# A change to a kernel

A Trainium2 kernel in raw Bass. Each change is traced through the code before it is run; then its result is given, and at the end why.

## The inputs

From the reference program:

~~~python
D_MODEL = 1024
BATCH = 1
SEQ = 1024
DEPTH = 1
N_MIXERS = 3
CONF_CONV_WIDTH = 31
POOL_WINDOWS = (2, 4, 8, 16)
POOL_GROUPS = len(POOL_WINDOWS)
POOL_GROUP_DIM = D_MODEL // POOL_GROUPS
SHORT_CONV_WIDTH = 3
FFN_CONV_WIDTH = 3
D_FF = 2816
RMS_EPS = 1e-6
LN_EPS = 1e-5
N_A = (DEPTH + N_MIXERS - 1) // N_MIXERS
N_B = (DEPTH + N_MIXERS - 2) // N_MIXERS
N_C = (DEPTH + N_MIXERS - 3) // N_MIXERS
GRID_W = 64
CTX_LEN = 256
D_HYENA = 512
HYENA_ORDER = 2
FILTER_EMB = 33
FILTER_WIDTH = 64
FILTER_TARGET = 1e-2
FAST_DECAY_PCT = 0.3
SLOW_DECAY_PCT = 1.5
N_HEADS = 4
HEAD_DIM = 64
D_ATTN = N_HEADS * 2 * HEAD_DIM
ROPE_BASE = 10000.0
Q_BLOCK = 128
D_FF_2 = ((8 * D_MODEL + 3 * 256 - 1) // (3 * 256)) * 256
EPS = 1e-6
OFF_Q = (HYENA_ORDER + 1) * D_HYENA
OFF_K = OFF_Q + D_ATTN
OFF_V = OFF_K + D_ATTN
OFF_G = OFF_V + D_ATTN
N_COLS = OFF_G + 2 * D_MODEL
_drawn_inputs = setup_inputs
def setup_inputs(seed=0):
    out = dict(first_inputs(seed))
    for name, value in second_inputs(seed + 1).items():
        if name != "x":
            out[name + "_2"] = value
    return out
def setup_inputs(seed=0):
    import zlib
    import numpy as np
    out = dict(_drawn_inputs(seed))
    spreads = {}
    factors = {'norm_pre_mix': 3.341,
     'norm_post_mix': 3.104,
     'norm_post_ffn': 3.889,
     'a_pw1_b': 7.538,
     'a_dw_b': 4.524,
     'a_ln_g': 2.956,
     'a_ln_b': 8.0,
     'a_pw2_b': 4.796,
     'f_dw_b': 6.905,
     'b_ada_2': 3.563,
     'g_mix_pre_2': 2.903,
     'g_mix_post_2': 4.299,
     'g_ffn_pre_2': 2.918,
     'g_ffn_post_2': 4.327,
     'hy_conv_b_2': 8.0,
     'hy_f_freq_2': 8.0,
     'lambda_q1_2': 4.681,
     'lambda_k1_2': 55.733,
     'att_subln_g_2': 36.738,
     'lambda_q2_2': 8.0,
     'lambda_k2_2': 8.0}
    for name, (base, spread) in spreads.items():
        noise = np.random.default_rng([zlib.crc32(name.encode()), seed]).standard_normal(out[name].shape)
        drawn = base * np.exp(spread * noise) if base else spread * noise
        out[name] = __import__('jax').numpy.asarray(drawn.astype(out[name].dtype))
    for name, factor in factors.items():
        out[name] = (out[name] * factor).astype(out[name].dtype)
    return out
~~~

## The kernel

This version passes the check below. Parts that the changes do not touch are left out, as marked.

~~~python
import math
from contextlib import ExitStack
import numpy as np
import concourse.bass as bass
from concourse import mybir
F32 = mybir.dt.float32
F32R = mybir.dt.float32r
ALU = mybir.AluOpType
ACT = mybir.ActivationFunctionType
AX = mybir.AxisListType
T = 1024
D = 1024
ND = 8
NCTX = 256
FF = 22
# ... lines 16 to 18 left out
TAPS = 31
# ... lines 20 to 36 left out
SLOT = 1024
NSLOT = 34
EXTRA = 256
# ... lines 40 to 48 stand in the diff
def u_at(i):
    return NSLOT * SLOT + EXTRA - (ND - i) * 1056
assert all(u_at(i) >= (26 + i) * SLOT for i in range(ND))
# ... lines 52 to 63 left out
class Marks:
# ... lines 65 to 72 left out
    def to(self, name, *key):
        return self._mark(name, key, 1)
    def land(self, name, *key):
        return self._mark(name, key, 16)
    def at(self, name, *key):
        return self.sems.get(STAGE_OF.get(name, name)), (self.known[(name, *key)] if self.sems else 0)
# ... lines 79 to 83 left out
    def wait_ge(self, sem, value):
        if sem is not None and value > self.seen.get(sem.name, 0):
            self.eng.wait_ge(sem, value)
            self.seen[sem.name] = value
class Counted:
    def then_inc(self, sem, by):
        return self
# ... lines 91 to 95 left out
class Ring:
    def __init__(self, n):
        self.n, self.uses, self.place = n, [], {}
    def take(self, key, *free):
        self.place[key] = len(self.uses)
        self.uses.append(free)
    def slot(self, *key):
        return self.place[key] % self.n
    def free(self, *key):
        at = self.place[key] - self.n
        return self.uses[at] if at >= 0 else ()
# ... lines 107 to 127 left out
    return out + list(mods)
OTHER = other_steps()
# ... lines 130 to 136 stand in the diff
    done = 0
    for c, fs in enumerate(CHUNKS):
        upto = min(fs[-1] + 2, FF)
        while done < upto:
# ... lines 141 to 144 left out
class Kernel:
# ... lines 146 to 148 left out
        self.W, self.weights = {}, []
        self.acc, self.tmp, self.aux = Ring(3), Ring(NTMP), (Ring(1), Ring(1))
# ... lines 151 to 155 left out
        for j, (_, _, split) in enumerate(self.weights):
# ... lines 157 to 159 left out
    def at(self, *event):
        return self.marks.at(*event)
    def to(self, *event):
        return self.marks.to(*event)
    def land(self, *event):
        return self.marks.land(*event)
    def F(self, s, n=1024, off=0):
        return self.m.mf[:, int(s * SLOT) + off:int(s * SLOT) + off + n]
    def R(self, s, n=1024, off=0):
        return self.m.mr[:, int(s * SLOT) + off:int(s * SLOT) + off + n]
    def V(self, name, i=0, n=1):
# ... lines 171 to 176 stand in the diff
        i = self.acc.slot(*key)
        return self.m.ps[:, 1024 * i:1024 * i + 1024]
    def TMP(self, *key):
        i = self.tmp.slot(*key)
        return self.m.tmp[:, SLOT * i:SLOT * i + SLOT]
    def AUX(self):
        return self.m.ps[:, 3072:4096]
    def RAWT(self, j):
        o = (j % RAW) * SLOT
        return self.m.raw[:, o:o + self.weights[j][1]]
    def WH(self, j):
        o = (j % HL) * SLOT
        return self.m.wh[:, o:o + self.weights[j][1]]
    def WL(self, j):
        o = (j % HL) * SLOT
# ... lines 192 to 197 stand in the diff
        return self.F(12 + 2 * part, 2048).rearrange("p (t c) -> p t c", c=512)
    def Z(self, hl, part):
        return self.R((16, 0)[hl] + 4 * part, 4096).rearrange("p (f c) -> p f c", c=512)
    def attention_places(self):
        mr, mf, ps = self.m.mr, self.m.mf, self.m.ps
# ... lines 203 to 208 left out
        at = 28 * SLOT
# ... lines 210 to 223 left out
    def weight(self, key, src, cols, split):
        self.W[key] = len(self.weights)
        self.weights.append((src, cols, split))
# ... lines 227 to 256 left out
        for step in ffn_steps():
# ... lines 258 to 274 left out
    def plan(self):
        d, acc, tmp = self.d, self.acc, self.tmp
# ... lines 277 to 281 left out
        self.aux[0].take(("cols", "x1"), ("sqrt", "n1"))
        self.mod_paired("m", 3)
# ... lines 284 to 290 stand in the diff
        for kind, s in OTHER:
            if kind != "f":
                self.mod_weights(kind, s)
                free = self.mod_free(kind, s)
                self.aux_take((kind, s), free, free)
# ... lines 296 to 307 stand in the diff
        self.aux_take(("mean",), [("mean",)], [("mean",)])
        for jb in (1, 2):
            self.mod_paired("a", jb)
        self.sums_plan("ln")
# ... lines 312 to 363 left out
        for f in range(24, 40):
            self.weight(("w_in", f), d["w_in"][f], 1024, "dve")
            acc.take(("w_in", f), ("gs", f))
# ... lines 367 to 379 stand in the diff
                    tmp.take(("is", o, tt), ("pmc", tt, 1))
                else:
                    tmp.take(("it", o, tt), ("ibut", o, tt, 1))
                    tmp.take(("is", o, tt), ("iturn", tt, 1))
# ... lines 384 to 431 left out
def tensor_program(e, k):
    w, m = Held(e), k.m
    ps, aux = m.ps, k.AUX()
    def product(j, kt, x, ready, outs, off=0, parts=None):
        wh, wl = k.WH(j), k.WL(j)
        for kk in range(kt):
            for event in ready(kk):
                w.wait_ge(*k.at(*event))
            a, b = off + 128 * kk, off + 128 * kk + 128
            hi, lo = x(kk)
            for t, (wt, xs) in enumerate(((wh, hi), (wh, lo), (wl, hi))):
                for n, out in enumerate(outs):
                    ins = e.matmul(out, wt[:, a:b], xs[n], start=kk == 0 and t == 0, stop=kk == kt - 1 and t == 2)
        return ins
# ... lines 446 to 453 left out
        for event in k.acc.free(*key):
# ... lines 455 to 465 left out
        for kk in range(kt):
# ... lines 467 to 480 left out
    def modulation(kind, jb, paired=True):
# ... lines 482 to 496 left out
    def modulation_turn(kind, jb, paired=True):
# ... lines 498 to 501 left out
        for i in range(4):
            ins = e.transpose(bank[:, 512 + i * rows:512 + (i + 1) * rows], m.row[0:rows, 128 * i:128 * i + 128],
                              m.ident[0:rows, 0:rows])
        ins.then_inc(*k.to("modT", kind, jb))
    def columns(src, first, last, *key):
        if first:
            hold_aux("cols", key[0], banks=(0,))
        for c in range(8):
            ins = e.matmul(ps[:, 3072 + c:3073 + c], src[:, 128 * c:128 * c + 128], m.ones[:, 0:1], start=first and c == 0,
                           stop=last and c == 7)
        ins.then_inc(*k.to("cols", *key))
    def spread(s, out, *key):
        t = k.TMP(*key)
        for n in range(2):
            w.wait_ge(*k.at("dg", s, 4 * n + 3))
            ins = e.matmul(out[:, 512 * n:512 * n + 512], m.ones[:, :], t[:, 512 * n:512 * n + 512], start=True, stop=True)
# ... lines 518 to 551 left out
        for step in ffn_steps():
# ... lines 553 to 562 left out
    def hidden_layer(layer):
# ... lines 564 to 568 left out
        else:
            w.wait_ge(*k.at("sin", 0))
            w.wait_ge(*k.at("fw2", 0))
            src, wt = m.mf[0:64, 25 * SLOT:26 * SLOT], m.fw[0:64, 64:128]
        for n in range(2):
            ins = e.matmul(aux[0:64, 512 * n:512 * n + 512], wt, src[:, 512 * n:512 * n + 512], start=True, stop=True)
        ins.then_inc(*k.to("hid", layer))
    def filter_step(s):
        o, step = s // 16, s % 16
        if step < 8:
            out = k.ACC("taps", o, step)
# ... lines 580 to 586 stand in the diff
                               m.mf[0:65, 3 * SLOT + c0:3 * SLOT + c0 + 512], start=True, stop=True)
            ins.then_inc(*k.to("taps", o, step))
            return
        kt, n = (step - 8) // 2, step % 2
        j = k.W["filt", o, kt, n]
        hold_weight(j)
        hold_acc("filt", o, kt, n)
# ... lines 594 to 600 stand in the diff
    hidden_layer(0)
    modulation("m", 2)
# ... lines 603 to 612 left out
    tiles_abreast([("pw1", n) for n in range(3)], 8, x, ready)
    for n in range(3, 2 * ND):
        tile(("pw1", n), 8, x, ready)
    turn = None
    for kind, s in OTHER:
# ... lines 618 to 620 left out
        if kind == "f":
            filter_step(s)
        else:
            modulation(kind, s, paired=False)
# ... lines 625 to 631 stand in the diff
    modulation("a", 1)
    modulation("a", 2)
    sum_columns("ln")
    hold_aux("spread", "ln")
# ... lines 636 to 649 left out
    def turned(f):
# ... lines 651 to 654 left out
        for b in range(2):
            hold_aux("turn", f, banks=(b,))
            for tt in range(4):
                ins = e.transpose(aux[:, 512 * b + 128 * tt:512 * b + 128 * tt + 128], (t, rev)[b][:, 128 * tt:128 * tt + 128],
                                  m.ident[:, :])
            ins.then_inc(*k.to("turn", f, b))
    tiles_abreast([("w_in", f) for f in range(3)], 8, x, ready)
    for f in range(12):
        if f >= 3:
            tile(("w_in", f), 8, x, ready)
# ... lines 665 to 675 left out
        product(j, 8, x, ready, halves(k.ACC("w_in", f))).then_inc(*k.to("tile" if f < 16 else "tilex", j))
# ... lines 677 to 681 left out
        tile(("w_in", f), 8, x, ready)
    for o in range(2):
        for ft in range(8):
# ... lines 685 to 687 left out
            for ab in range(2):
                src = ab if ft in EVEN else 1 - ab
                ins = product(j, 4, lambda kk: ([k.PM(0, src)[:, kk, :]], [k.PM(1, src)[:, kk, :]]),
# ... lines 691 to 693 left out
        for tt in range(4):
# ... lines 695 to 701 left out
                        [k.ACC("idft", o, tt)[:, 512 * b:512 * b + 512]]).then_inc(*k.to("tile", j))
# ... lines 703 to 723 left out
        for event in k.pt.free(*key):
# ... lines 725 to 743 left out
    def turn_weights(n, after):
# ... lines 745 to 747 left out
        for c in range(10):
            if c == 8:
                hold_po_of(after)
            ins = e.transpose(k.PT[:, 128 * c:128 * c + 128], ex[:, 128 * c:128 * c + 128], m.ident[:, :])
        ins.then_inc(*k.to("atturn", n))
    def values(n):
# ... lines 754 to 759 left out
        for event in k.po.free("po", n):
            w.wait_ge(*k.at(*event))
        for c in range(10):
            for t, (x, y) in enumerate(((0, 0), (0, 1), (1, 0))):
                ins = e.matmul(k.PO, k.vh[x][:, 128 * c:128 * c + 128], k.at_[y][:, c, :], start=c == 0 and t == 0,
                               stop=c == 9 and t == 2)
        ins.then_inc(*k.to("values", n))
    def head_columns(hd):
        hold_pt("cols", hd)
        w.wait_ge(*k.at("osq", hd))
        for c in range(8):
            ins = e.matmul(ps[:, 3072 + c:3073 + c], k.S(0)[:, 128 * c:128 * c + 128], m.ones[:, 0:1], start=c == 0, stop=c == 7)
        ins.then_inc(*k.to("ocols", hd))
    def head_spread(hd):
        hold_pt("spread", hd)
        t = k.TMP("diag", "o", hd)
        for n in range(2):
            w.wait_ge(*k.at("odg", hd, 4 * n + 3))
            ins = e.matmul(k.PT[:, 512 * n:512 * n + 512], m.ones[:, :], t[:, 512 * n:512 * n + 512], start=True, stop=True)
# ... lines 779 to 815 left out
def ring_free(s, i):
    for c, fs in enumerate(CHUNKS):
        if i - 5 in fs:
            return (s + "_dn", c, ND - 1)
# ... lines 820 to 831 stand in the diff
    split = 0
    def split_to(n):
        nonlocal split
        while split < min(n, len(k.weights)):
            j = split
            if k.weights[j][2]:
                w.wait_ge(*k.at(f"raw{j % RAW}", j))
                if k.slot_user[j] is not None:
                    w.wait_ge(*k.at("tile", k.slot_user[j]))
                e.copy(k.WH(j), k.RAWT(j)).then_inc(*k.to("whi", j))
            split += 1
    def hold_tmp(*key):
        for event in k.tmp.free(*key):
            w.wait_ge(*k.at(*event))
    row_before = None
    def modulation_row(kind, jb, paired=True):
# ... lines 848 to 858 left out
    def root(s, eps, event, scale=1.0):
# ... lines 860 to 867 left out
    def sum_square(s, i, src, event):
        w.wait_ge(*k.at(*event))
        hold_tmp("sum", s, i)
        e.activation(k.TMP("sum", s, i), src, ACT.Square).then_inc(*k.to("sumsq", s, i))
# ... lines 872 to 880 left out
    def abreast_weights(first):
        split_to(k.W[first] + 3)
        split_to(k.W[first] + 4)
# ... lines 884 to 907 left out
    def ffn(s, slots, out, ring_first, out_free, acc_free):
        abreast_weights((s + "_up", 0, 0))
        for step in ffn_steps():
            if step[0] == "up":
# ... lines 912 to 915 left out
                if s == "f":
                    for n in range(2):
# ... lines 918 to 920 left out
                        e.activation(k.TMP("cv", i, n), k.ACC(s + "_up", i, n), ACT.Identity, bias=k.V("fdb", f),
                                     scale=k.V("fdw", 3 * f + 2)).then_inc(*k.to("cvb", i, n))
# ... lines 923 to 937 left out
                e.copy(k.R(slots[0][i % 5]), src).then_inc(*k.to("uhi", s, i))
            else:
                _, c, i = step
                split_to(k.W[s + "_dn", c, i] + 3)
                if c == 0:
# ... lines 943 to 945 left out
                    e.copy(out(i), k.ACC(s + "_dn", c, i)).then_inc(*k.to("y", s, i))
                if c == len(CHUNKS) - 1:
                    output_square(s, i, out(i), ("yadd", s, c, i), acc_free)
    def hidden_sine(layer):
# ... lines 950 to 995 stand in the diff
        w.wait_ge(*k.at("tile", k.W["filt", o, kt, n]))
        hold_tmp("filt", o, kt, n)
        e.copy(k.TMP("filt", o, kt, n)[:, 0:512], k.ACC("filt", o, kt, n)[:, 0:512]).then_inc(*k.to("fcopy", o, kt, n))
    w.wait_ge(*k.at("eps", 1))
    w.wait_ge(*k.at("vec", 0))
    e.activation(k.COL("cact", 0, 8), k.V("c1", 0, 8), ACT.Silu).then_inc(*k.to("cact", 0))
    e.activation(k.COL("cact2", 0, 16), k.V("c2", 0, 16), ACT.Silu).then_inc(*k.to("cact", 1))
# ... lines 1003 to 1005 left out
    for i in range(ND):
# ... lines 1007 to 1009 left out
        e.activation(k.TMP("x1sq", i) if i else k.S(0), k.F(i), ACT.Square).then_inc(*k.to("x1sq", i))
    for jb in range(3):
        modulation_row("m", jb)
    root(("n1",), RMS_EPS, ("cols", "x1", 0))
    modulation_row("m", 3)
# ... lines 1015 to 1021 stand in the diff
            if 2 * i + n >= 3:
                split_to(k.W["pw1", 2 * i + n] + 3)
        w.wait_ge(*k.at("tile", k.W["pw1", 2 * i + 1]))
        hold_tmp("glu", i)
# ... lines 1026 to 1033 stand in the diff
            modulation_row(*row, paired=False)
            row = None
        if kind == "f":
            filter_step(s)
# ... lines 1038 to 1053 stand in the diff
    modulation_row("a", 2)
    for i in range(ND):
        t = k.TMP("ln", i)
        w.wait_ge(*k.at("lnmul", i))
        e.activation(t, t, ACT.Silu, bias=k.V("lnb", i)).then_inc(*k.to("lnsilu", i))
        w.wait_ge(*k.at("lnsilu", i))
        w.wait_ge(*k.at("tile", k.W["filt", 1, 3, 1]))
        e.copy(k.R(8 + i), t).then_inc(*k.to("lnhi", i))
# ... lines 1062 to 1069 left out
    def turned(f):
        b0 = aux[:, 0:512].rearrange("p (t c) -> p t c", c=128)
        b1 = aux[:, 512:1024].rearrange("p (t c) -> p t c", c=128)
# ... lines 1073 to 1129 left out
        for ft in range(8):
# ... lines 1131 to 1135 left out
        for tt in range(4):
# ... lines 1137 to 1221 left out
        e.activation(e0, e0, ACT.Copy, scale=k.STAT(n, 4)).then_inc(*k.to("atscale", n))
# ... lines 1223 to 1246 left out
def vector_program(e, k):
    w, m = Held(e), k.m
    aux = k.AUX()
    split = 0
    def split_to(n):
        nonlocal split
        while split < min(n, len(k.weights)):
            j = split
            if k.weights[j][2] == "dve":
                w.wait_ge(*k.at("whi", j))
                e.tensor_tensor(k.WL(j), k.RAWT(j), k.WH(j).bitcast(F32), ALU.subtract).then_inc(*k.to("wlo_dve", j))
            split += 1
    def hold_tmp(*key):
        for event in k.tmp.free(*key):
            w.wait_ge(*k.at(*event))
    def modulation_add(kind, jb, paired=True):
# ... lines 1263 to 1302 left out
    def norm(s, x, x_ready, shift, hi, lo, after=()):
# ... lines 1304 to 1306 left out
    def abreast_weights(first):
        split_to(k.W[first] + 3)
        split_to(k.W[first] + 4)
# ... lines 1310 to 1338 left out
        for step in ffn_steps():
# ... lines 1340 to 1382 left out
    def hidden_argument(layer):
# ... lines 1384 to 1386 left out
        e.tensor_scalar(arg, aux[0:64, :], m.fw[0:64, 128 + layer:129 + layer], m.fw[0:64, 130:131], ALU.add,
                        ALU.mult).then_inc(*k.to("hts", layer))
    def hidden_reduce(layer):
        arg, turns = (m.mf[0:64, u_at(i):u_at(i) + 1024] for i in (6, 7))
        w.wait_ge(*k.at("hts", layer))
        e.tensor_scalar(turns, arg, 1 / (2 * math.pi), MAGIC, ALU.mult, ALU.add).then_inc(*k.to("hred", layer, 0))
        w.wait_ge(*k.at("hred", layer, 0))
        e.tensor_scalar(turns, turns, MAGIC, None, ALU.subtract).then_inc(*k.to("hred", layer, 1))
        for n, c in enumerate((C1, C2, C3)):
            w.wait_ge(*k.at("hred", layer, n + 1))
# ... lines 1397 to 1450 stand in the diff
        split_to(k.W["filt", o, kt, n] + 3)
        w.wait_ge(*k.at("fcopy", o, kt, n))
        hold_tmp("filtout", o, kt, n)
        e.tensor_tensor(t3[:, 0:512], te[:, 0:512], ps[:, 512:1024], ALU.add).then_inc(*k.to("fbut", o, kt, n, 0))
        if n == 0:
            e.tensor_tensor(t3[:, 512:1024], te[:, 0:512], ps[:, 512:1024], ALU.subtract).then_inc(*k.to("fbut", o, kt, n, 1))
        else:
            e.tensor_tensor(t3[:, 512:1024], ps[:, 512:1024], te[:, 0:512], ALU.subtract).then_inc(*k.to("fbut", o, kt, n, 1))
# ... lines 1459 to 1470 left out
    e.tensor_scalar(k.COL("nlam"), k.COL("nlam"), -LAM_INIT, None, ALU.add).then_inc(*k.to("nlam", 1))
    for i in range(1, ND):
# ... lines 1473 to 1475 left out
        e.tensor_tensor(k.S(0), k.S(0), k.TMP("x1sq", i), ALU.add).then_inc(*k.to("x1add", i))
# ... lines 1477 to 1481 left out
        modulation_add("m", jb)
    rs = k.COL("rs", 0, 8)
# ... lines 1484 to 1508 stand in the diff
            modulation_add(*row, paired=False)
            row = None
        if kind == "f":
            filter_step(s)
# ... lines 1513 to 1515 left out
        conv_steps(turns, TAPS_PER_STEP)
    modulation_add(*row, paired=False)
    conv_steps(turns, 1000)
    for jb in (1, 2):
# ... lines 1520 to 1527 stand in the diff
            e.tensor_tensor(t, t, k.TMP("sum", "ln", i), ALU.add).then_inc(*k.to("lnadd", "ln", i))
    split_to(k.W["pw2", 0] + 3)
    diagonal(("ln",), "diag", "ln")
    modulation_add("a", 1)
    modulation_add("a", 2)
    w.wait_ge(*k.at("spread", "ln"))
    for i in range(ND + 1):
# ... lines 1535 to 1541 stand in the diff
            e.tensor_tensor(k.R(15 + i), k.TMP("ln", i - 1), k.R(7 + i).bitcast(F32), ALU.subtract).then_inc(*k.to("lnlo", i - 1))
    project("pw2")
    hold_mod("a", 2)
    post_gain(k.COL("mod", 16, 8), k.V("npo", 0, 8), "ypw2")
# ... lines 1546 to 1624 left out
        for ft in range(8):
# ... lines 1626 to 1647 left out
        for tt in range(4):
# ... lines 1649 to 1745 left out
    for i in range(ND):
        for n, nm in enumerate(("hy_up", "att_up")):
# ... lines 1748 to 1751 left out
            e.tensor_tensor(t, k.ACC(nm, i), t, ALU.mult).then_inc(*k.to("mg", i, n))
        w.wait_ge(*k.at("mghi", i))
        e.tensor_tensor(k.R(20 + i), k.TMP("mg", i, 0), k.R(12 + i).bitcast(F32), ALU.subtract).then_inc(*k.to("mglo", i))
# ... lines 1755 to 1761 left out
    ffn("g", GSLOTS, lambda i: k.F(i), [(f"st{i}", "x3") for i in range(ND)] + [("prelo", "n4", ND - 1), last])
    hold_mod("a", 11)
    post_gain(k.COL("ada", 40, 8), k.V("g2b", 0, 8), "yg")
# ... lines 1765 to 1782 stand in the diff
            if i > 1:
                w.wait_ge(*k.at("yacc", s, i - 1))
            e.tensor_tensor(k.S(0), k.S(0), k.TMP("ysq", s, i), ALU.add).then_inc(*k.to("yacc", s, i))
    def sums_added(s):
        for i in (1, 3, 5):
# ... lines 1788 to 1857 stand in the diff
    sums_added("n3")
    for f in range(12, 20):
        t = k.TMP("qk", f)
# ... lines 1861 to 1874 stand in the diff
    w.wait_ge(*k.at("hm", 1, 7, 3))
    for i in range(2):
        for x in range(2):
            e.memset(k.qz[i][x][64 - 64 * i:128 - 64 * i, :].bitcast(F32), 0.0).then_inc(*k.to("qzero", 2 * i + x))
    for i in range(ND):
# ... lines 1880 to 1882 left out
        e.tensor_tensor(t, t, k.TMP("mg", i, 1), ALU.add).then_inc(*k.to("mgadd", i))
# ... lines 1884 to 1890 left out
def sync_program(e, k):
# ... lines 1892 to 1910 left out
    def hold_tmp(*key):
        for event in k.tmp.free(*key):
            w.wait_ge(*k.at(*event))
# ... lines 1914 to 1926 left out
    def again(i, dst, key):
        w.wait_ge(*k.at(f"st{i}", key))
        channel(f"x{i}")
        e.dma_start(dst, d[key][i]).then_inc(*k.land(f"x{i}", key))
    def ffn(s):
        feed(k.W[s + "_up", 1, 0] + RAW)
        for step in ffn_steps():
            if step[0] == "up":
                feed(k.W[s + "_up", step[1], 1] + RAW)
            else:
# ... lines 1937 to 1948 stand in the diff
            return
        kt, n = (step - 8) // 2, step % 2
        feed(k.W["filt", o, kt, n] + RAW)
        t = k.TMP("filtout", o, kt, n)
        for half in range(2):
            w.wait_ge(*k.at("fbut", o, kt, n, half))
            channel(f"hst{half}")
            e.dma_start(d["H"][o, kt + 4 * half][:, 512 * n:512 * n + 512],
                        t[:, 512 * half:512 * half + 512]).then_inc(*k.land(f"hst{half}", o, kt, n))
    e.dma_start(m.vec[:, :], d["vec"]).then_inc(*k.land("vec", 0))
    e.dma_start(m.ident[:, :], d["ident"]).then_inc(*k.land("ident", 0))
    for i in range(ND):
        e.dma_start(k.F(i), d["xT"][i]).then_inc(*k.land(f"x{i}", "x"))
    e.dma_start(m.dbias[:, :], d["dbias"]).then_inc(*k.land("dbias", 0))
    e.dma_start(m.lamv[:, :], d["lamv"]).then_inc(*k.land("lam", 0))
    feed_modulation("m", 0)
    feed_modulation("m", 1)
    e.dma_start(m.mf[0:33, 24 * SLOT:25 * SLOT], d["zT"]).then_inc(*k.land("fz", 0))
    e.dma_start(m.fw[0:33, 0:64], d["fw1"]).then_inc(*k.land("fw1", 0))
    e.dma_start(m.fw[0:64, 64:128], d["fw2"]).then_inc(*k.land("fw2", 0))
    e.dma_start(m.fw[0:64, 128:131], d["fsmall"]).then_inc(*k.land("fs", 0))
    feed_modulation("m", 2)
# ... lines 1971 to 1976 stand in the diff
        else:
            feed_modulation(kind, s)
    feed_modulation("a", 1)
    feed_modulation("a", 2)
# ... lines 1981 to 1988 stand in the diff
    project("pw2")
    residual("pw2", lambda i: k.F(i), "x1", (3, 4), ("f_up", 0, 0))
# ... lines 1991 to 2009 left out
    for f in range(12, 24):
# ... lines 2011 to 2016 left out
        dst = d[("q", "k", "v")[which]][hd]
# ... lines 2018 to 2029 left out
        for ft in range(8):
# ... lines 2031 to 2038 left out
        for tt in range(4):
# ... lines 2040 to 2088 left out
def build(nc, dram):
    with ExitStack() as ctx:
# ... lines 2091 to 2108 left out
        m.dbias = sb("dbias", 1024, rows=1)
# ... lines 2110 to 2119 left out
        m.tmp = sb("tmp", NTMP * SLOT)
# ... lines 2121 to 2123 left out
        m.mf = Area(nc, "mainf", F32, base, size)
        m.mr = Area(nc, "mainr", F32R, base, size)
        assert base + 4 * size <= nc.sbuf_usable_end
        m.ps = ctx.enter_context(nc.psum_tensor("ps", [128, 4096], F32))
# ... lines 2128 to 2166 left out
    plus, minus = np.cos(th) + np.sin(th), np.cos(th) - np.sin(th)
    dft = np.stack([plus, minus], 0).transpose(1, 4, 0, 3, 2).reshape(8, 128, 1024)
    even = np.isin(np.arange(8), (0, 1, 6, 7))[:, None, None, None]
    pair = [np.where(even, plus, minus), np.where(even, minus, plus)]
    idft = np.stack(pair, 0).transpose(3, 0, 2, 1, 4).reshape(8, 128, 1024)
    lag = np.stack([2 * np.arange(512), 2 * np.arange(512) + 1]).reshape(8, 128)
    ph = np.pi * ((2 * low[:, :, None, None] + 1) * lag[None, None] % 4096) / 2048
    filt = np.stack([np.cos(ph), np.sin(ph)], 1).transpose(0, 1, 4, 3, 2).reshape(8, 128, 1024)
# ... lines 2175 to 2186 left out
    sin = np.stack([-np.sin(ang), np.sin(ang)], 1).reshape(64, T)
# ... lines 2188 to 2191 left out
    pair = [x for n in range(FF) for x in (n, n + FF)]
# ... lines 2193 to 2210 left out
    out["pw1"] = tiles(i["a_pw1_w"][0], k8, [x for n in n8 for x in (n, n + 8)])
    out["pw2"] = tiles(i["a_pw2_w"][0], k8, n8)
    out["f_up"] = tiles(i["f_up_w"][0], k8, pair)
    out["w_in"] = tiles(i["w_in_2"][0], k8, range(40))
# ... lines 2215 to 2233 left out
~~~

## The check

Each version is built for the chip and then run in the instruction-level simulator with its race detector on. The run must end, and the outputs must be finite and agree with the reference within bounds. A version can fail by a data race, a semaphore race, a deadlock, NaN or inf, wrong values, a read of memory that it has not written, or a refusal by the build. The simulator fills memory that was never written with NaN and refuses most reads of bytes that still belong to an earlier tile. The race detector takes semaphore waits and drains, with what follows from them, as order. Queue order serves between TensorE's matmuls and transposes, except in the row-tile case below; on another engine it does not order a compute instruction's write after an earlier compute instruction's read, whatever the distance. It also counts as data races, when nothing orders them, two engines on one PSUM bank and 32-partition quadrant, reads included; two matmuls from different row tiles of one tiling mode into one bank and quadrant; and two Pool instructions in which different Q7 cores both read or both write the same 16 partitions, the cores being counted from each operand's start partition. A wait on an engine's compute instruction covers its earlier compute instructions. Most reads of SBUF or PSUM bytes last written under another tensor's name are refused, padding included.

## Change 1, to the kernel above

~~~diff
--- before.py
+++ after.py
@@ -40,9 +40,9 @@
 RAW = 4
 HL = 3
 NTMP = 5
-TAPS_PER_TILE = 16
-TAPS_PER_STEP = 3
-POOL_TAPS = 4
+TAPS_PER_TILE = 15
+TAPS_PER_STEP = 4
+CONV_OUT = (24, 25, 0, 1, 2, 6, 7, 26)
 UW = T + TAPS - 1
 EVEN = (0, 1, 6, 7)
 CHAIN = (0, 2, 4)
@@ -130,7 +130,7 @@
 def conv_after(i):
     done = 0
     for n in range(i + 1):
-        take = min(TAPS_PER_TILE if n < ND - 1 else 4, 2 * (TAPS - POOL_TAPS + 1) * ((n + 1) // 2) - done)
+        take = min(TAPS_PER_TILE if n < ND - 1 else 4, 2 * (TAPS - 1) * ((n + 1) // 2) - done)
         done += take
     return take
 def ffn_steps():
@@ -171,6 +171,10 @@
         return self.m.vec[:, VOFF[name] + i:VOFF[name] + i + n]
     def COL(self, name, i=0, n=1):
         return self.m.col[name][:, i:i + n]
+    def CV(self, i):
+        return self.F(CONV_OUT[i])
+    def U(self, i):
+        return self.m.mf[:, u_at(i):u_at(i) + UW]
     def S(self, i):
         return self.m.st[:, 1024 * i:1024 * i + 1024]
     def ACC(self, *key):
@@ -192,6 +196,8 @@
         return self.m.wl[:, o:o + self.weights[j][1]]
     def lo_event(self, j):
         return ("wlo_" + self.weights[j][2], j)
+    def TAPS_OF(self, hl, step):
+        return self.R(8 + 4 * hl, 12288).rearrange("p (n c) -> p n c", c=4096)[:, 0::2, 512 * step:512 * step + 512]
     def PM(self, hl, part):
         return self.R((24, 8)[hl] + 2 * part, 2048).rearrange("p (t c) -> p t c", c=512)
     def LU(self, part):
@@ -284,7 +290,7 @@
         self.aux_take(("hid", 1), [("hts", 1)], [("hts", 1)])
         self.norm_plan("n1")
         for n in range(2 * ND):
-            self.weight(("pw1", n), d["pw1"][n], 1024, "pool")
+            self.weight(("pw1", n), d["pw1"][n], 1024, "dve")
             acc.take(("pw1", n), ("gate", n // 2) if n % 2 else ("glu", n // 2))
             if n % 2:
                 tmp.take(("glu", n // 2), ("glu", n // 2))
@@ -296,12 +302,11 @@
                 continue
             o, step = s // 16, s % 16
             if step < 8:
-                acc.take(("taps", o, step), ("dec", o, step, 1))
-                tmp.take(("taps", o, step), ("tlo", o, step, 1))
-                tmp.take(("tapsum", o, step), ("tlo", o, step, 1))
+                acc.take(("taps", o, step), ("dec", o, step))
+                tmp.take(("taps", o, step), ("tlo", o, step))
             else:
                 kt, n = (step - 8) // 2, step % 2
-                self.weight(("filt", o, kt, n), d["filt"][2 * kt + n], 1024, "pool")
+                self.weight(("filt", o, kt, n), d["filt"][2 * kt + n], 1024, "dve")
                 acc.take(("filt", o, kt, n), ("fcopy", o, kt, n), ("fbut", o, kt, n, 1))
                 tmp.take(("filt", o, kt, n), ("fbut", o, kt, n, 1))
                 tmp.take(("filtout", o, kt, n), ("hst0", o, kt, n), ("hst1", o, kt, n))
@@ -367,13 +372,13 @@
             tmp.take(("gs", f), (f"gate{f % 2}", f))
         for o in range(2):
             for ft in range(8):
-                self.weight(("dft", o, ft), d["dft"][ft], 1024, "pool")
+                self.weight(("dft", o, ft), d["dft"][ft], 1024, "dve")
                 acc.take(("dft", o, ft), ("hm", o, ft, 3))
                 tmp.take(("hm", o, ft), ("zlo", o, ft, 1))
                 tmp.take(("hs", o, ft), ("hc", o, ft, 1))
             for tt in range(4):
                 for w in range(2):
-                    self.weight(("idft", o, tt, w), d["idft"][2 * tt + w], 1024, "pool")
+                    self.weight(("idft", o, tt, w), d["idft"][2 * tt + w], 1024, "dve")
                 acc.take(("idft", o, tt), ("icopy", o, tt), ("ibut", o, tt, 1))
                 if o == 0:
                     tmp.take(("it", o, tt), ("pmlo", tt, 1))
@@ -580,7 +585,7 @@
             hold_acc("taps", o, step)
             w.wait_ge(*k.at("sin", 1))
             w.wait_ge(*k.at("hid1row", 0))
-            w.wait_ge(*k.at("fw3", 0))
+            w.wait_ge(*k.at("fw3d", 1))
             for dr in range(2):
                 c0 = (2 * o + dr) * 512
                 ins = e.matmul(out[:, 512 * dr:512 * dr + 512], m.ex[0:65, 128 * step:128 * step + 128],
@@ -594,7 +599,7 @@
         for par in range(2):
             out = k.ACC("filt", o, kt, n)[:, 512 * par:512 * par + 512]
             ins = product(j, 4, lambda kk: ([k.R(8 + 8 * n, 512, 512 * (4 * par + kk))], [k.R(12 + 8 * n, 512, 512 * (4 * par + kk))]),
-                          lambda kk: [("thi", o, 4 * par + kk, n), ("tlo", o, 4 * par + kk, n)], [out], 512 * par)
+                          lambda kk: [("thi", o, 4 * par + kk), ("tlo", o, 4 * par + kk)], [out], 512 * par)
         ins.then_inc(*k.to("tile", j))
     modulation("m", 0)
     modulation("m", 1)
@@ -625,7 +630,7 @@
             turn = (kind, s)
     modulation_turn(*turn, paired=False)
     hold_aux("mean")
-    w.wait_ge(*k.at("csum_pool", ND - 1))
+    w.wait_ge(*k.at("csum", ND - 1))
     for n in range(2):
         ins = e.matmul(aux[:, 512 * n:512 * n + 512], m.ones[:, :], k.S(0)[:, 512 * n:512 * n + 512], start=True, stop=True)
     ins.then_inc(*k.to("meanmm", 0))
@@ -820,12 +825,10 @@
     return None
 def conv_turns():
     for pair in range(ND // 2):
-        for tap in range(-1, TAPS - POOL_TAPS):
+        for tap in range(TAPS - 1):
             for j in range(2):
                 yield pair, tap, j
         yield pair, None, None
-def shared_turn(tap, j):
-    return tap // 4 if tap >= 0 and tap % 4 == 2 * j and tap // 4 < POOL_TAPS else None
 def scalar_program(e, k):
     w, m = Held(e), k.m
     aux = k.AUX()
@@ -950,46 +953,16 @@
         dst = (m.mf[0:64, 25 * SLOT:26 * SLOT], m.ex[0:64, 0:1024])[layer]
         w.wait_ge(*k.at("hclip", layer))
         e.activation(dst, m.mf[0:64, u_at(6):u_at(6) + 1024], ACT.Sin).then_inc(*k.to("sin", layer))
-    products = 0
-    def conv_steps(turns, n):
-        nonlocal products
-        for pair, tap, j in turns:
-            if tap is None:
-                if pair == 0:
-                    w.wait_ge(*k.at("conv", 0, TAPS - POOL_TAPS - 1))
-                    e.copy(k.S(0), k.F(24)).then_inc(*k.to("csum_act", 0))
-                continue
-            q = shared_turn(tap, j)
-            if q is not None:
-                i = 2 * pair + j
-                tap_at = TAPS - 1 - POOL_TAPS + q
-                w.wait_ge(*k.at("glu", i))
-                w.wait_ge(*k.at("pad", ND - 1))
-                w.wait_ge(*k.at("prelo", "n1", ND - 1))
-                if q == 0:
-                    dst = k.F(i % 2)
-                    if pair:
-                        w.wait_ge(*k.at("conv", i - 2, TAPS - POOL_TAPS - 1))
-                else:
-                    dst = k.F((2, 6, 7)[products % 3])
-                    if products >= 3:
-                        w.wait_ge(*k.at("padd", products - 3))
-                    products += 1
-                u = m.mf[:, u_at(i):u_at(i) + UW]
-                e.activation(dst, u[:, tap_at:tap_at + T], ACT.Copy, scale=k.V("dww", TAPS * i + tap_at)).then_inc(*k.to("prod", i, q))
-            n -= 1
-            if n == 0:
-                return
     def filter_step(s):
         o, step = s // 16, s % 16
         if step < 8:
-            for n in range(2):
-                f = k.TMP("tapsum", o, step)[:, 512 * n:512 * n + 512]
-                w.wait_ge(*k.at("tapsum", o, step, n))
-                w.wait_ge(*k.at("tile", k.W["pw1", 2 * ND - 1]))
-                if o:
-                    w.wait_ge(*k.at("tile", k.W["filt", 0, 3, 1]))
-                e.copy(k.R(8 + 8 * n, 512, 512 * step), f).then_inc(*k.to("thi", o, step, n))
+            w.wait_ge(*k.at("dec", o, step))
+            if step == 0:
+                w.wait_ge(*k.at("dbadd", o, 3))
+            w.wait_ge(*k.at("tile", k.W["pw1", 2 * ND - 1]))
+            if o:
+                w.wait_ge(*k.at("tile", k.W["filt", 0, 3, 1]))
+            e.copy(k.TAPS_OF(0, step), k.TMP("taps", o, step).rearrange("p (n c) -> p n c", c=512)).then_inc(*k.to("thi", o, step))
             return
         kt, n = (step - 8) // 2, step % 2
         split_to(k.W["filt", o, kt, n] + 3)
@@ -1015,7 +988,6 @@
     hidden_sine(0)
     split_to(k.W["pw1", 0] + 3)
     norm_upper("n1", lambda i: k.R(8 + i), lambda i: k.COL("mod", i))
-    turns = conv_turns()
     abreast_weights(("pw1", 0))
     for i in range(ND):
         for n in range(2):
@@ -1026,8 +998,11 @@
         e.activation(k.TMP("glu", i), k.ACC("pw1", 2 * i + 1), ACT.Sigmoid, bias=k.V("b1", 8 + i)).then_inc(*k.to("gate", i))
         if i == 0:
             hidden_sine(1)
-        if conv_after(i):
-            conv_steps(turns, conv_after(i))
+        w.wait_ge(*k.at("glu", i))
+        if i == 7:
+            w.wait_ge(*k.at("conv", 1, TAPS - 2))
+        e.activation(k.CV(i), k.U(i)[:, TAPS - 1:UW], ACT.Identity, bias=k.V("dwb", i),
+                     scale=k.V("dww", TAPS * i + TAPS - 1)).then_inc(*k.to("conv0", i))
     row = None
     for kind, s in OTHER:
         if row:
@@ -1038,16 +1013,14 @@
         else:
             modulation_weights(kind, s, HL)
             row = (kind, s)
-        conv_steps(turns, TAPS_PER_STEP)
     modulation_row(*row, paired=False)
-    conv_steps(turns, 1000)
     w.wait_ge(*k.at("meanmm", 0))
     w.wait_ge(*k.at("prelo", "n1", ND - 1))
     e.copy(k.S(1), aux).then_inc(*k.to("mean"))
     for jb in (1, 2):
         modulation_weights("a", jb, 1)
     for i in range(ND):
-        sum_square("ln", i, k.F(24 + i), ("cen", i))
+        sum_square("ln", i, k.CV(i), ("cen", i))
     split_to(k.W["pw2", 0] + 3)
     root(("ln",), LN_EPS, ("cols", "ln", ND - 1))
     modulation_row("a", 1)
@@ -1397,54 +1370,60 @@
             e.scalar_tensor_tensor(out=arg, in0=turns, scalar=-c, in1=arg, op0=ALU.mult, op1=ALU.add).then_inc(*k.to("hred", layer, n + 2))
         w.wait_ge(*k.at("hred", layer, 4))
         e.tensor_scalar(arg, arg, PI_IN, -PI_IN, ALU.min, ALU.max).then_inc(*k.to("hclip", layer))
-    last_tap = TAPS - POOL_TAPS - 1
     def conv_steps(turns, n):
         for pair, tap, j in turns:
             if tap is None:
-                if pair == ND // 2 - 1:
-                    for i in (ND - 2, ND - 1):
-                        w.wait_ge(*k.at("conv", i, last_tap))
-                        if i == ND - 2:
-                            w.wait_ge(*k.at("csum_pool", i - 1))
-                            e.tensor_tensor(k.S(0), k.S(0), k.F(24 + i), ALU.add).then_inc(*k.to("csum_half", i))
+                for i in (2 * pair, 2 * pair + 1):
+                    w.wait_ge(*k.at("conv", i, TAPS - 2))
+                    if i == 0:
+                        continue
+                    if i > 1:
+                        w.wait_ge(*k.at("csum", i - 1))
+                    e.tensor_tensor(k.S(0), k.S(0) if i > 1 else k.CV(0), k.CV(i), ALU.add).then_inc(*k.to("csum", i))
                 continue
             i = 2 * pair + j
-            u, v = m.mf[:, u_at(i):u_at(i) + UW], k.F(24 + i)
-            if tap < 0:
-                w.wait_ge(*k.at("glu", i))
+            v = k.CV(i)
+            if tap:
+                w.wait_ge(*k.at("conv", i, tap - 1))
+            else:
+                w.wait_ge(*k.at("conv0", i))
                 w.wait_ge(*k.at("pad", ND - 1))
-                w.wait_ge(*k.at("sin", 1))
-                if pair:
-                    w.wait_ge(*k.at("conv", 2 * pair - 1, last_tap))
-                e.tensor_scalar(v, u[:, TAPS - 1:UW], k.V("dww", TAPS * i + TAPS - 1), k.V("dwb", i), ALU.mult,
-                                ALU.add).then_inc(*k.to("conv", i, tap))
-            elif tap < last_tap:
-                w.wait_ge(*k.at("conv", i, tap - 1))
-                e.scalar_tensor_tensor(out=v, in0=u[:, tap:tap + T], scalar=k.V("dww", TAPS * i + tap), in1=v, op0=ALU.mult,
-                                       op1=ALU.add).then_inc(*k.to("conv", i, tap))
-            else:
-                w.wait_ge(*k.at("conv", i, tap - 1))
-                w.wait_ge(*k.at("padd", 6 * pair + 4 + j))
-                e.tensor_tensor(v, v, k.F(j), ALU.add).then_inc(*k.to("conv", i, tap))
+            e.scalar_tensor_tensor(out=v, in0=k.U(i)[:, tap:tap + T], scalar=k.V("dww", TAPS * i + tap), in1=v, op0=ALU.mult,
+                                   op1=ALU.add).then_inc(*k.to("conv", i, tap))
             n -= 1
             if n == 0:
                 return
+    def filter_pairs():
+        f, b = (m.mf[0:65, 3 * SLOT:5 * SLOT].rearrange("p (o d c) -> p o d c", d=2, c=512)[:, :, n, :] for n in range(2))
+        w.wait_ge(*k.at("fw3", 0))
+        e.tensor_tensor(f, f, b, ALU.add).then_inc(*k.to("fw3d", 0))
+        w.wait_ge(*k.at("fw3d", 0))
+        e.scalar_tensor_tensor(out=b, in0=b, scalar=-2.0, in1=f, op0=ALU.mult, op1=ALU.add).then_inc(*k.to("fw3d", 1))
     def filter_step(s):
         o, step = s // 16, s % 16
         if step < 8:
-            dec, t = k.F(5, 512, 512 * (step % 2)), k.TMP("taps", o, step)
+            t = k.TMP("taps", o, step).rearrange("p (n c) -> p n c", c=512)
+            dec = k.F(5, 512, 512 * (step % 2)).unsqueeze(1).broadcast_to([128, 2, 512])
             w.wait_ge(*k.at("taps", o, step))
             w.wait_ge(*k.at(f"dec{step % 2}", o, step))
             hold_tmp("taps", o, step)
-            for dr in range(2):
-                e.tensor_tensor(t[:, 512 * dr:512 * dr + 512], k.ACC("taps", o, step)[:, 512 * dr:512 * dr + 512], dec,
-                                ALU.mult).then_inc(*k.to("dec", o, step, dr))
+            e.tensor_tensor(t, k.ACC("taps", o, step).rearrange("p (n c) -> p n c", c=512), dec,
+                            ALU.mult).then_inc(*k.to("dec", o, step))
             if step == 0:
+                plus, minus = (k.TMP("taps", o, 0)[0:1, 512 * n:512 * n + 512] for n in range(2))
                 w.wait_ge(*k.at("dbias", 0))
-                w.wait_ge(*k.at("dec", o, 0, 1))
-                e.scalar_tensor_tensor(out=t[0:1, 0:512], in0=m.dbias[0:1, 512 * o:512 * o + 512], scalar=1.0 / 2048,
-                                       in1=t[0:1, 0:512], op0=ALU.mult, op1=ALU.add).then_inc(*k.to("dbadd", o, 0))
-                e.memset(t[0:1, 512:1024], 0.0).then_inc(*k.to("dbadd", o, 1))
+                w.wait_ge(*k.at("dec", o, 0))
+                e.tensor_tensor(plus, plus, minus, ALU.add).then_inc(*k.to("dbadd", o, 0))
+                w.wait_ge(*k.at("dbadd", o, 0))
+                e.scalar_tensor_tensor(out=plus, in0=m.dbias[0:1, 512 * o:512 * o + 512], scalar=1.0 / 1024, in1=plus,
+                                       op0=ALU.mult, op1=ALU.add).then_inc(*k.to("dbadd", o, 1))
+                w.wait_ge(*k.at("dbadd", o, 1))
+                e.tensor_scalar(minus, plus, 0.5, None, ALU.mult).then_inc(*k.to("dbadd", o, 2))
+                w.wait_ge(*k.at("dbadd", o, 2))
+                e.tensor_scalar(plus, plus, 0.5, None, ALU.mult).then_inc(*k.to("dbadd", o, 3))
+            w.wait_ge(*k.at("thi", o, step))
+            w.wait_ge(*k.at("dec", o, step))
+            e.tensor_tensor(k.TAPS_OF(1, step), t, k.TAPS_OF(0, step).bitcast(F32), ALU.subtract).then_inc(*k.to("tlo", o, step))
             return
         kt, n = (step - 8) // 2, step % 2
         te, t3, ps = k.TMP("filt", o, kt, n), k.TMP("filtout", o, kt, n), k.ACC("filt", o, kt, n)
@@ -1484,25 +1463,32 @@
     modulation_add("m", 3)
     w.wait_ge(*k.at("ident", 0))
     diagonal(("n1",), "diag", "n1")
+    split_to(k.W["pw1", 0] + 3)
     hidden_argument(1)
     hold_mod("m", 3)
     gain(k.COL("gm", 0, 8), k.COL("mod", 8, 8), k.V("npm", 0, 8), "n1")
     norm("n1", lambda i: k.F(i), lambda i: [(f"x{i}", "x")], lambda i: k.COL("mod", i), 8, 16)
     turns = conv_turns()
     hidden_reduce(1)
+    abreast_weights(("pw1", 0))
     for i in range(ND):
+        for n in range(2):
+            if 2 * i + n >= 3:
+                split_to(k.W["pw1", 2 * i + n] + 3)
         w.wait_ge(*k.at("gate", i))
         w.wait_ge(*k.at("tile", k.W["pw1", 2 * i]))
         if i:
             w.wait_ge(*k.at("sin", 1))
-        e.scalar_tensor_tensor(out=m.mf[:, u_at(i):u_at(i) + UW][:, TAPS - 1:UW], in0=k.ACC("pw1", 2 * i), scalar=k.V("b1", i),
+        e.scalar_tensor_tensor(out=k.U(i)[:, TAPS - 1:UW], in0=k.ACC("pw1", 2 * i), scalar=k.V("b1", i),
                                in1=k.TMP("glu", i), op0=ALU.add, op1=ALU.mult).then_inc(*k.to("glu", i))
         if i == 0:
             w.wait_ge(*k.at("sin", 1))
             for n in range(ND):
-                e.memset(m.mf[:, u_at(n):u_at(n) + UW][:, 0:TAPS - 1], 0.0).then_inc(*k.to("pad", n))
+                e.memset(k.U(n)[:, 0:TAPS - 1], 0.0).then_inc(*k.to("pad", n))
         if conv_after(i):
             conv_steps(turns, conv_after(i))
+        if i == ND - 2:
+            filter_pairs()
     row = None
     for kind, s in OTHER:
         if row:
@@ -1520,8 +1506,8 @@
         modulation_weights("a", jb, 1)
     w.wait_ge(*k.at("mean"))
     for i in range(ND):
-        w.wait_ge(*k.at("csum_pool", ND - 1))
-        e.tensor_tensor(k.F(24 + i), k.F(24 + i), k.S(1), ALU.subtract).then_inc(*k.to("cen", i))
+        w.wait_ge(*k.at("csum", ND - 1))
+        e.tensor_tensor(k.CV(i), k.CV(i), k.S(1), ALU.subtract).then_inc(*k.to("cen", i))
         if i < ND - 2 and i % 2:
             t = k.TMP("sum", "ln", i - 1)
             w.wait_ge(*k.at("sumsq", "ln", i))
@@ -1535,7 +1521,7 @@
         if i < ND:
             hold_tmp("ln", i)
             w.wait_ge(*k.at("cen", i))
-            e.scalar_tensor_tensor(out=k.TMP("ln", i), in0=k.F(24 + i), scalar=k.V("lng", i), in1=aux, op0=ALU.mult,
+            e.scalar_tensor_tensor(out=k.TMP("ln", i), in0=k.CV(i), scalar=k.V("lng", i), in1=aux, op0=ALU.mult,
                                    op1=ALU.mult).then_inc(*k.to("lnmul", i))
         if i:
             w.wait_ge(*k.at("lnhi", i - 1))
@@ -1765,18 +1751,6 @@
     residual("g", lambda i: k.F(i), lambda i: k.F(10 + i), "x3", (), None, None)
 def gpsimd_program(e, k):
     w, m = Held(e), k.m
-    split = 0
-    def split_to(n):
-        nonlocal split
-        while split < min(n, len(k.weights)):
-            j = split
-            if k.weights[j][2] == "pool":
-                w.wait_ge(*k.at("whi", j))
-                e.tensor_tensor(k.WL(j), k.RAWT(j), k.WH(j).bitcast(F32), ALU.subtract).then_inc(*k.to("wlo_pool", j))
-            split += 1
-    def hold_tmp(*key):
-        for event in k.tmp.free(*key):
-            w.wait_ge(*k.at(*event))
     def squares_added(s):
         for i in range(1, ND - 1):
             w.wait_ge(*k.at("ysq", s, i))
@@ -1788,70 +1762,6 @@
             t = k.TMP("sum", s, i - 1)
             w.wait_ge(*k.at("sumsq", s, i))
             e.tensor_tensor(t, t, k.TMP("sum", s, i), ALU.add).then_inc(*k.to("sumadd", s, i))
-    products = 0
-    last_tap = TAPS - POOL_TAPS - 1
-    def conv_steps(turns, n):
-        nonlocal products
-        for pair, tap, j in turns:
-            if tap is None:
-                for i in (2 * pair, 2 * pair + 1):
-                    if i in (0, ND - 2):
-                        continue
-                    w.wait_ge(*k.at("conv", i, last_tap))
-                    if i == 1:
-                        w.wait_ge(*k.at("csum_act", 0))
-                    elif i == ND - 1:
-                        w.wait_ge(*k.at("csum_half", ND - 2))
-                    else:
-                        w.wait_ge(*k.at("csum_pool", i - 1))
-                    e.tensor_tensor(k.S(0), k.S(0), k.F(24 + i), ALU.add).then_inc(*k.to("csum_pool", i))
-                continue
-            q = shared_turn(tap, j)
-            if q:
-                i = 2 * pair + j
-                w.wait_ge(*k.at("prod", i, q))
-                if q == 1:
-                    w.wait_ge(*k.at("prod", i, 0))
-                else:
-                    w.wait_ge(*k.at("padd", products - 2))
-                e.tensor_tensor(k.F(i % 2), k.F(i % 2), k.F((2, 6, 7)[products % 3]), ALU.add).then_inc(*k.to("padd", products))
-                products += 1
-            n -= 1
-            if n == 0:
-                return
-    def filter_step(s):
-        o, step = s // 16, s % 16
-        if step >= 8:
-            split_to(k.W["filt", o, (step - 8) // 2, step % 2] + 3)
-            return
-        t, f = k.TMP("taps", o, step), k.TMP("tapsum", o, step)
-        w.wait_ge(*k.at("dec", o, step, 1))
-        if step == 0:
-            w.wait_ge(*k.at("dbadd", o, 1))
-        hold_tmp("tapsum", o, step)
-        for n, op in ((0, ALU.add), (1, ALU.subtract)):
-            e.tensor_tensor(f[:, 512 * n:512 * n + 512], t[:, 0:512], t[:, 512:1024], op).then_inc(*k.to("tapsum", o, step, n))
-        for n in range(2):
-            w.wait_ge(*k.at("thi", o, step, n))
-            w.wait_ge(*k.at("tapsum", o, step, n))
-            e.tensor_tensor(k.R(12 + 8 * n, 512, 512 * step), f[:, 512 * n:512 * n + 512],
-                            k.R(8 + 8 * n, 512, 512 * step).bitcast(F32), ALU.subtract).then_inc(*k.to("tlo", o, step, n))
-    split_to(k.W["pw1", 0] + 3)
-    split_to(k.W["pw1", 0] + 4)
-    turns = conv_turns()
-    for i in range(ND):
-        for n in range(2):
-            if 2 * i + n >= 3:
-                split_to(k.W["pw1", 2 * i + n] + 3)
-        if conv_after(i):
-            conv_steps(turns, conv_after(i))
-    for kind, s in OTHER:
-        if kind == "f":
-            filter_step(s)
-        else:
-            split_to(k.W[kind, s, 3] + HL)
-        conv_steps(turns, TAPS_PER_STEP)
-    conv_steps(turns, 1000)
     squares_added("pw2")
     sums_added("n2")
     squares_added("f")
@@ -1861,14 +1771,6 @@
         w.wait_ge(*k.at("shuf", f))
         w.wait_ge(*k.at("rope", 0))
         e.tensor_tensor(t, t, k.F(28), ALU.mult).then_inc(*k.to("ropecos", f))
-    for f in range(24, 40):
-        split_to(k.W["w_in", f] + 3)
-    for o in range(2):
-        for ft in range(8):
-            split_to(k.W["dft", o, ft] + 3)
-        for tt in range(4):
-            for b in range(2):
-                split_to(k.W["idft", o, tt, b] + 3)
     for c in range(4):
         w.wait_ge(*k.at("zmul", c))
     w.wait_ge(*k.at("tile", k.W["idft", 1, 3, 1]))
@@ -1937,12 +1839,9 @@
                 feed(k.W[s + "_dn", step[1], step[2]] + RAW)
     def filter_step(s):
         o, step = s // 16, s % 16
-        if s == 0:
-            w.wait_ge(*k.at("prelo", "n1", ND - 1))
-            e.dma_start(m.mf[0:65, 3 * SLOT:5 * SLOT], d["fw3"]).then_inc(*k.land("fw3", 0))
         if step < 8:
             if (o, step) >= (0, 2):
-                w.wait_ge(*k.at("dec", *((o, step - 2) if step >= 2 else (o - 1, step + 6)), 1))
+                w.wait_ge(*k.at("dec", *((o, step - 2) if step >= 2 else (o - 1, step + 6))))
             w.wait_ge(*k.at("tile", k.W["pw1", 2 * ND - 1]))
             channel(f"dec{step % 2}")
             e.dma_start(k.F(5, 512, 512 * (step % 2)), d["decay"][step]).then_inc(*k.land(f"dec{step % 2}", o, step))
@@ -1971,6 +1870,9 @@
     feed_modulation("m", 3)
     for n in range(2, 2 * ND):
         feed(k.W["pw1", n] + RAW)
+        if n == 4:
+            w.wait_ge(*k.at("prelo", "n1", ND - 1))
+            e.dma_start(m.mf[0:65, 3 * SLOT:5 * SLOT], d["fw3"]).then_inc(*k.land("fw3", 0))
     for kind, s in OTHER:
         if kind == "f":
             filter_step(s)
@@ -1981,8 +1883,7 @@
     w.wait_ge(*k.at("tile", k.W["filt", 1, 3, 1]))
     for half in range(2):
         w.wait_ge(*k.at(f"hst{half}", 1, 3, 1))
-    for i in (ND - 2, ND - 1):
-        w.wait_ge(*k.at("conv", i, TAPS - POOL_TAPS - 1))
+    w.wait_ge(*k.at("lnmul", ND - 1))
     for i in range(ND):
         channel(f"x{i}")
         e.dma_start(k.F(i), d["xT"][i]).then_inc(*k.land(f"x{i}", "x again"))
~~~

### Trace

1. Hunks in order.
- Constants: 15 taps per tile, 4 per step; `CONV_OUT` places conv outputs in slots 24, 25, 0, 1, 2, 6, 7, 26; `POOL_TAPS` goes.
- `conv_after`: 30 taps per channel block. New views `CV`, `U`, `TAPS_OF`.
- Plan: pw1, filt, dft, idft weights become "dve"; `tapsum` leaves the tmp ring; `dec` and `tlo` get one event per step.
- Tensor: taps wait `fw3d`; filter products wait one `thi`/`tlo`; mean waits `csum`.
- Scalar: its conv products go; `conv0` writes the last tap plus bias; one strided `thi` copy.
- - Vector: takes conv taps 0..29, `csum`, `filter_pairs`, `tlo`, and the pw1/filt/dft/idft low splits.
- Pool: splits, conv sums and filter steps go.
- Sync: fw3 loads at n == 4; "x again" waits `lnmul` 7.

2. Addresses. `u_at(i)` = 34·1024 + 256 − (8−i)·1056 = 26624 + 1056·i, and `UW` is 1054. U(0) is 26624..27678, U(1) starts at 27680, and U(7) ends at 35070, below 35072. CV(7) is slot 26, 26624..27648, so it lies wholly inside U(0) and touches no other U. CV(0) and CV(1) are slots 24 and 25; the rest hold x. Slots 3, 4 and 5 (fw3, decay) are unused by CV.

3. Does `conv0` 7 destroy U(0) too early? Its line is `if i == 7: w.wait_ge(*k.at("conv", 1, TAPS - 2))`. Turns alternate (pair, tap, 0), (pair, tap, 1), so conv(1, 29) is turn 60 and follows conv(0, 29). That wait covers the vector readers. The scalar reader `conv0` 0 was awaited by conv(0, 0). No race.

4. Can that wait hang? `conv_after` gives 0 at i=0, then 15 at i=1,2,3,4 (limits 60, 45, 90, 75), so turn 60 is issued at vector i=4, then 15, 15, 4. Vector i=4 needs `conv0` only of blocks 0 and 1. Scalar issues `gate` 7 before the wait, so no cycle. At i=1 the vector issues `glu` 1 before its taps wait for `conv0` 1, and scalar's `conv0` 1 waits only for `glu` 1.

5. Is x still needed when `conv0` 2 writes slot 0? The removed scalar wait was `prelo n1`. `glu` 2 is issued on vector after `norm("n1", ...)`, and a wait covers the engine's earlier instructions. Scalar's own `x1sq` reads of x were awaited by vector's `x1add`, so they are ordered by that chain, not by queue order. Slots 24 and 25 held zT and the first sine: scalar runs `hidden_sine(1)` before `conv0` 0; it waits `hclip` 1, then `hts` 1, then the second hidden matmul. Both TensorE reads are complete.

6. Conv tap in full: `in0=k.U(i)[:, tap:tap + T]`, tap 0..29; tap 0 waits `conv0` and `pad` 7, later taps wait the one before. `conv0` reads columns 30..1053, all written by `glu`, so it needs no pad. It adds dwb once. Pads for U(6), U(7) follow the `sin` 1 wait, which frees the sine scratch there. Tap count is 30 + 1 = 31, as `TAPS`.

7. Sum: csum 1 writes S(0) = CV(0) + CV(1), with no read of stale S(0); csum 2..7 each wait the preceding csum and the block's last tap. The old S(0) reader, the x1 columns matmul, precedes the n1 root and hence the vector's norm. The last None is consumed by the final `conv_steps(turns, 1000)` at the latest, so csum 7 is raised before the mean waits.

8. `filter_pairs`: the view has o=2, d=2, c=512 over 2048 columns, matching `c0 = (2 * o + dr) * 512`. f becomes f+b; then b becomes −2b + (f+b) = f−b. The second waits the first; TensorE waits `fw3d` 1. Fw3 lands after `prelo n1`, when x in slots 3 and 4 is spent. At n == 4 sync has fed through pw1 7, needing the low split of pw1 3, which vector's `abreast_weights` makes before its loop; `filter_pairs` at i=6 is reachable.

9. Bias row. Formerly both outputs were f + bias/2048. Now plus = (f+b) + (f−b) = 2f, plus bias/1024; then minus = half, plus = half. Same value. Four operations, each awaiting the preceding; scalar's `thi` waits `dbadd` 3. The shared decay multiplies sum and difference alike.

10. `TAPS_OF(0)` views 12288 columns from slot 8 as three blocks of 4096 and takes 0 and 2: slots 8 and 16. `TAPS_OF(1)` gives 12 and 20 and ends at slot 24. TensorE reads `R(8 + 8 * n ...)` and `R(12 + 8 * n ...)`, the same bytes. Overwriting waits the last pw1 tile, and for o=1 the last filt tile. `tlo` inherits those through `thi`. All are within 128 partitions; SBUF views and PSUM reads by vector are legal. The tmp slot is freed by `tlo`, after both readers.

11. Does vector waiting for `thi` close a loop? Scalar's `thi` waits `dec`, which vector issued before. Ahead of it scalar may owe a modulation row; vector's `modulation_add(*row...)` for that row comes earlier in its own order. No cycle shows.

12. Low splits on vector. pw1: `whi` 3 needs tile 0, which needs n1's `prelo`, issued before `abreast_weights`. At i=3, n=1, `whi` 9 needs tile 8−2 = 6, whose accumulator slot is freed by tile 3's `gate` 1. Tile indices trail enough. WL reuse is safe since scalar's `whi` waits the slot's former tile. Filt has a printed vector `split_to`; the dft/idft loops of vector are left out, so whether they split there cannot be read.

13. "x again" waits `lnmul` 7. That follows `split_to(k.W["pw2", 0] + 3)` on vector, so pw2 0..2 must be fed before sync's wait. The body of `feed_modulation` is left out; with the printed pattern `feed(W + RAW)`, RAW = 4, three weights beyond the last modulation weight are fed, which suffices. Reads of CV by scalar's squares precede the ln root, hence `lnmul`, so the overwrite is ordered.

14. Pool removals: `split_to` and `hold_tmp` have no printed user left there. Remaining Pool work keeps explicit waits `ysq`, `shuf`, `rope`, `idft`, `hm`. Events on a changed engine include `tlo` and the splits; `tlo` now has vector as sole incrementer on the printed lines, though the `STAGE_OF` table is left out.

15. Weighing. No printed line yields a fault. The riskiest new access is slot 26 written over U(0), closed by the wait on conv(1, `TAPS - 2`). Remaining risk is a hang through the unseen feed and split lines. The forecast is that it passes.

Verdict before the run: it passes the check (chance of passing: 79 in 100).

### Result

The version read memory that it had not written, or went out of bounds.

~~~text
RuntimeError: Attempt to read data for sbuf tensor mainr_8192_16384_49 (id: 20) accessed memory that's potentially conflicting with
  - mainr_8192_20480_62 (line 118, 
~~~

## Trying a fix

The message, cut after `(line 118, `, says that a read under `mainr_8192_16384_49` meets bytes of `mainr_8192_20480_62`. The numbers fit start and end columns. `TAPS_OF(0, step)` takes `self.R(8, 12288)`, columns 8192 to 20480, and scalar's `thi` copy writes through it. The filter products read `k.R(8 + 8 * n, 512, ...)`; for n = 0 that lies in 8192 to 16384, likely a shared tensor that `Area` gives to narrow views. Step 10 equated bytes, but names differ. The single strided `thi` copy set it off. `TAPS_OF(1, step)`, 12288 to 24576, makes the same slip for `tlo`. The repair has to write under the names that TensorE reads. Reading through `TAPS_OF` instead would leave two interleaved wide tensors, so each half gets its narrow view and its own event.

~~~diff
--- before.py
+++ after.py
@@ -197,6 +197,6 @@
     def lo_event(self, j):
         return ("wlo_" + self.weights[j][2], j)
-    def TAPS_OF(self, hl, step):
-        return self.R(8 + 4 * hl, 12288).rearrange("p (n c) -> p n c", c=4096)[:, 0::2, 512 * step:512 * step + 512]
+    def TAPS_OF(self, hl, n, step):
+        return self.R(8 + 4 * hl + 8 * n, 512, 512 * step)
     def PM(self, hl, part):
         return self.R((24, 8)[hl] + 2 * part, 2048).rearrange("p (t c) -> p t c", c=512)
@@ -304,5 +304,5 @@
             if step < 8:
                 acc.take(("taps", o, step), ("dec", o, step))
-                tmp.take(("taps", o, step), ("tlo", o, step))
+                tmp.take(("taps", o, step), ("tlo", o, step, 1))
             else:
                 kt, n = (step - 8) // 2, step % 2
@@ -600,5 +600,5 @@
             out = k.ACC("filt", o, kt, n)[:, 512 * par:512 * par + 512]
             ins = product(j, 4, lambda kk: ([k.R(8 + 8 * n, 512, 512 * (4 * par + kk))], [k.R(12 + 8 * n, 512, 512 * (4 * par + kk))]),
-                          lambda kk: [("thi", o, 4 * par + kk), ("tlo", o, 4 * par + kk)], [out], 512 * par)
+                          lambda kk: [("thi", o, 4 * par + kk, n), ("tlo", o, 4 * par + kk, n)], [out], 512 * par)
         ins.then_inc(*k.to("tile", j))
     modulation("m", 0)
@@ -963,5 +963,6 @@
             if o:
                 w.wait_ge(*k.at("tile", k.W["filt", 0, 3, 1]))
-            e.copy(k.TAPS_OF(0, step), k.TMP("taps", o, step).rearrange("p (n c) -> p n c", c=512)).then_inc(*k.to("thi", o, step))
+            for n in range(2):
+                e.copy(k.TAPS_OF(0, n, step), k.TMP("taps", o, step)[:, 512 * n:512 * n + 512]).then_inc(*k.to("thi", o, step, n))
             return
         kt, n = (step - 8) // 2, step % 2
@@ -1422,7 +1423,9 @@
                 w.wait_ge(*k.at("dbadd", o, 2))
                 e.tensor_scalar(plus, plus, 0.5, None, ALU.mult).then_inc(*k.to("dbadd", o, 3))
-            w.wait_ge(*k.at("thi", o, step))
             w.wait_ge(*k.at("dec", o, step))
-            e.tensor_tensor(k.TAPS_OF(1, step), t, k.TAPS_OF(0, step).bitcast(F32), ALU.subtract).then_inc(*k.to("tlo", o, step))
+            for n in range(2):
+                w.wait_ge(*k.at("thi", o, step, n))
+                e.tensor_tensor(k.TAPS_OF(1, n, step), k.TMP("taps", o, step)[:, 512 * n:512 * n + 512],
+                                k.TAPS_OF(0, n, step).bitcast(F32), ALU.subtract).then_inc(*k.to("tlo", o, step, n))
             return
         kt, n = (step - 8) // 2, step % 2
~~~

Scalar, vector and TensorE now name every tap block by the same 512-column view, so the refused read should go. The halves cover the same columns as before. Each product waits for its own `thi` and `tlo`, and `tlo` 1 frees the tmp slot after both halves are read. No slot or byte is added. What remains is a later fault hidden so far, such as the mean, the reload or the unseen dft splits; passing is more likely than not. Chance of passing: 82 in 100.

The patched version passed the check.

The pass confirms that the refused read is gone; the patched version was not run on a chip. Writers and reader touch the same addresses as before, so the patch only quiets the check. It gives up the single strided `thi` copy and `tlo` subtraction, with one event each. "The repair has to write under the names that TensorE reads" is too strong: changing the reader's view would also meet the rule. How `Area` names views was a guess, and the `tlo` hunk was not tested alone.

## Why change 1 failed

The check's own rule decides the case: most reads of bytes last written under another tensor's name are refused, and this one was. Before the change, writer and reader both used `R(8 + 8 * n, 512, ...)` for the high parts and `R(12 + 8 * n, 512, ...)` for the low parts. By the address arithmetic a chip would read the intended bytes in the failing version too (not run on a chip).

The trace in hindsight. Step 10 went wrong: "TensorE reads `R(8 + 8 * n ...)` and `R(12 + 8 * n ...)`, the same bytes." The addresses are right, but the name under which they were written was never compared. The printed code gave grounds for the question: `m.mf` and `m.mr` are `Area` objects rather than single tensors, and writer and reader took views of different widths. That different slices get different names is not printed, so the failure could be suspected but not established. Step 15 then chose slot 26 over U(0) as the riskiest access and passed over this mixed view.

Step 12 also writes "8−2 = 6" for the tile that `whi` 9 waits on; with `HL = 3` the sum is 9 − 3 = 6, the same tile. The patched version leaves both of those places as they were.

To carry over. When a change alters the view through which an aliased area is written or read, compare the tensor name under which the bytes were last written with the name under which each reader reaches them, as well as the addresses. Where the naming code is not at hand, views of different widths are a reason to ask, not a proof of a fault.
